# A change to a kernel

A Trainium2 kernel in raw Bass. Each change is traced through the code before it is run; then its result is given, and at the end why.

## The inputs

From the reference program:

~~~python
D_MODEL = 1024
BATCH = 1
SEQ = 256
DEPTH = 2
D_MIX = D_MODEL
GROUP_W = D_MIX // 4
MLA_HEADS = 4
MLA_NOPE = 64
MLA_ROPE = 32
MLA_V = GROUP_W // MLA_HEADS
MLA_Q_LORA = 192
MLA_KV_LORA = 128
ML_HEADS = 4
ML_DH = GROUP_W // ML_HEADS
ML_CHUNK = 64
SC_CH = GROUP_W
SC_WIDTH = 3
DF_HEADS = 4
DF_V = GROUP_W // DF_HEADS
DF_DK = DF_V // 2
Q_BLOCK = 128
ROPE_THETA = 10000.0
N_EXPERTS = 16
N_GROUPS = 4
E_PER_GROUP = N_EXPERTS // N_GROUPS
TOPK_GROUPS = 1
TOP_K = 2
D_EXPERT = 256
DN_ALPHA = (2 * DEPTH) ** 0.25
DN_BETA = (8 * DEPTH) ** -0.25
LN_EPS = 1e-5
RMS_EPS = 1e-6
IN_SIZES = (
    MLA_Q_LORA, MLA_KV_LORA, MLA_ROPE,
    GROUP_W, GROUP_W, GROUP_W, ML_HEADS, ML_HEADS, GROUP_W,
    SC_CH, SC_CH, SC_CH,
    2 * DF_HEADS * DF_DK, 2 * DF_HEADS * DF_DK, DF_HEADS * DF_V,
)
IN_COLS = sum(IN_SIZES)
kernel_name = "hybrid_mla_mlstm_conv_diffattn_grouped_moe"
_drawn_inputs = setup_inputs
def setup_inputs(seed: int = 0) -> dict:
    key = jax.random.key(seed)
    ks = iter(jax.random.split(key, 32))
    f32 = jnp.float32
    L = DEPTH
    def nrm(shape, scale):
        return jax.random.normal(next(ks), shape, f32) * scale
    def gain(shape):
        return 1.0 + nrm(shape, 0.02)
    return {
        "x": nrm((BATCH, SEQ, D_MODEL), 1.0),
        "c": nrm((BATCH, D_MODEL), 1.0),
        "w_ada": nrm((L, D_MODEL, 6 * D_MODEL), 0.5 * D_MODEL ** -0.5),
        "b_ada": nrm((L, 6 * D_MODEL), 0.02),
        "w_in": nrm((L, D_MODEL, IN_COLS), D_MODEL ** -0.5),
        "mla_g_q": gain((L, MLA_Q_LORA)),
        "mla_g_kv": gain((L, MLA_KV_LORA)),
        "mla_w_uq": nrm((L, MLA_Q_LORA, MLA_HEADS * (MLA_NOPE + MLA_ROPE)), MLA_Q_LORA ** -0.5),
        "mla_w_ukv": nrm((L, MLA_KV_LORA, MLA_HEADS * (MLA_NOPE + MLA_V)), MLA_KV_LORA ** -0.5),
        "ml_b_i": nrm((L, ML_HEADS), 0.1),
        "ml_b_f": jnp.linspace(3.0, 6.0, ML_HEADS, dtype=f32)[None, :] + nrm((L, ML_HEADS), 0.1),
        "sc_w": nrm((L, SC_WIDTH, SC_CH), SC_WIDTH ** -0.5),
        "df_lq1": nrm((L, DF_DK), 0.1),
        "df_lk1": nrm((L, DF_DK), 0.1),
        "df_lq2": nrm((L, DF_DK), 0.1),
        "df_lk2": nrm((L, DF_DK), 0.1),
        "df_g": gain((L, DF_V)),
        "w_out": nrm((L, D_MIX, D_MODEL), DN_BETA * D_MIX ** -0.5),
        "ln1_g": gain((L, D_MODEL)),
        "ln1_b": nrm((L, D_MODEL), 0.02),
        "w_router": nrm((D_MODEL, N_EXPERTS), D_MODEL ** -0.5),
        "b_router": nrm((N_EXPERTS,), 0.01),
        "w1": nrm((L, N_EXPERTS, D_MODEL, D_EXPERT), D_MODEL ** -0.5),
        "w3": nrm((L, N_EXPERTS, D_MODEL, D_EXPERT), D_MODEL ** -0.5),
        "w2": nrm((L, N_EXPERTS, D_EXPERT, D_MODEL), DN_BETA * D_EXPERT ** -0.5),
        "ln2_g": gain((L, D_MODEL)),
        "ln2_b": nrm((L, D_MODEL), 0.02),
    }
def setup_inputs(seed=0):
    import zlib
    import numpy as np
    out = dict(_drawn_inputs(seed))
    spreads = {}
    factors = {'mla_g_q': 8.0,
     'mla_g_kv': 8.0,
     'mla_w_uq': 2.813,
     'ml_b_i': 3.382,
     'df_lq1': 5.457,
     'df_lk1': 4.554,
     'df_lq2': 8.0,
     'df_lk2': 6.02,
     'df_g': 8.0}
    for name, (base, spread) in spreads.items():
        noise = np.random.default_rng([zlib.crc32(name.encode()), seed]).standard_normal(out[name].shape)
        drawn = base * np.exp(spread * noise) if base else spread * noise
        out[name] = __import__('jax').numpy.asarray(drawn.astype(out[name].dtype))
    for name, factor in factors.items():
        out[name] = (out[name] * factor).astype(out[name].dtype)
    return out
~~~

## The kernel

This version passes the check below. Parts that the changes do not touch are left out, as marked.

~~~python
import math
from collections import namedtuple
from contextlib import ExitStack
import concourse.bass as bass
import numpy as np
from concourse import mybir
F32 = mybir.dt.float32
F32R = mybir.dt.float32r
BF16 = mybir.dt.bfloat16
I32 = mybir.dt.int32
ENG = mybir.EngineType
ALU = mybir.AluOpType
# ... lines 13 to 15 left out
D = 1024
S = 256
NT = S // P
KC = D // P
DEPTH = 2
# ... lines 21 to 24 left out
DK = 32
GW = 256
N_EXP, N_GRP = 16, 4
MOD_W = 32
F_EXP = 256
# ... lines 30 to 33 left out
W_IN_TILES = [(0, 256, "a"), (256, 96, "a2"), (2152, 256, "dq"), (2408, 256, "dk"), (2664, 256, "dv"),
              (1120, 264, "gates_o"), (864, 256, "mv"), (352, 256, "mq"), (608, 256, "mk"),
              (1384, 256, "cb"), (1640, 256, "cc"), (1896, 256, "ch")]
NW_IN = len(W_IN_TILES)
W_WIDTH = 264
W_HI = 3
# ... lines 40 to 46 stand in the diff
E_DOWN = (8, 9)
N_CHUNKS = 2 * N_EXP
E_WORDS = KC * F_EXP
ADA_W = 1024
# ... lines 51 to 68 stand in the diff
C_GQ, C_GKV, C_DFG, C_L, C_BI, C_BF, C_SC = 0, 192, 320, 384, 512, 513, 514
N_CUR = 520
K_COS, K_SIN, K_PRIO, K_LI = 0, 2 * ROPE, 4 * ROPE, 4 * ROPE + N_EXP
K_IOTA = K_LI + 2 * DEPTH
# ... lines 73 to 75 left out
MOE_SEMS = ("up_first silu_done h_ready h_turned ht_out yg_hi yg_lo turned_back from_act from_dve "
# ... lines 77 to 103 left out
def build(nc, a, out):
    ctx = ExitStack()
    with ctx:
# ... lines 107 to 110 left out
        bank = [ctx.enter_context(nc.psum_tensor(f"bank{i}", [P, 512], F32)) for i in range(8)]
# ... lines 112 to 132 left out
        gate_row = at("gate_row", [P, 2, D], gate_at)
# ... lines 134 to 150 left out
        ada_open = ada_ring + [at(f"ada_open{i}", [P, ADA_W], slots_at + 4 * slot_bytes + 4 * ADA_W * i)
                               for i in range(ADA_OPEN - ADA_SLOTS)]
        assert 4 * ADA_W * (ADA_OPEN - ADA_SLOTS) <= 3 * slot_bytes
        mod_acc = sb("mod_acc", [P, ADA_COLS])
# ... lines 155 to 165 left out
        c_col = sb("c_col", [P, KC])
# ... lines 167 to 214 left out
        ones = ident_mask[:, P:2 * P]
# ... lines 216 to 242 left out
        acc_zero = sem("acc_zero")
        acc_bias = sem("acc_bias")
        acc_bias_rest = sem("acc_bias_rest")
# ... lines 246 to 248 left out
        chunk_done, down_done = sem("chunk_done"), sem("down_done")
        ada_in_sem = [sem(f"ada_loaded{i}") for i in range(ADA_OPEN)]
        ada_free = sem("ada_free")
# ... lines 252 to 258 left out
        acc_first = sem("acc_first")
        acc_rest = sem("acc_rest")
        acc_last = sem("acc_last")
        mod_cols = sem("mod_cols")
        mcol_ready = sem("mcol_ready")
        var_ready = sem("var_ready")
# ... lines 265 to 273 left out
        z_out = sem("z_out")
# ... lines 275 to 290 left out
        qk_ready = sem("qk_ready")
        qk_t = sem("qk_t")
        qT_out = sem("qT_out")
        kT_out = sem("kT_out")
        lam_dots = sem("lam_dots")
        lam_exp = sem("lam_exp")
        rows_g = sem("rows_g")
        rows_g_out = sem("rows_g_out")
        cols2 = sem("cols2")
        s_done = sem("s_done")
        max_ready = sem("max_ready")
        p_act = sem("p_act")
        p_dve = sem("p_dve")
# ... lines 304 to 308 left out
        y_ready = sem("y_ready")
# ... lines 310 to 323 left out
        to_slot_ready = sem("to_slot_ready")
        sorted_done = sem("sorted_done")
# ... lines 326 to 338 stand in the diff
            "xn_hi_ready": 2, "xn_lo_ready": 2, "to_slot_ready": 1, "sorted_done": 8, "us_hi_out": 8,
            "us_diff": 8, "us_lo_out": 8, "gates_ready": 1, "e_hi_ready": N_CHUNKS, "e_lo_ready": N_CHUNKS, "chunk_done": N_CHUNKS,
            "down_done": N_EXP, "w_free": W_TILES,
        }
        def layer_view(l):
            def nth(of, n):
                return of, l * per_layer[of.name] + n
            return nth
# ... lines 347 to 351 left out
        for l in range(DEPTH):
            loads = [(("w", l, n), w_slot(l, n), 16) for n in range(W_TILES)]
            loads += [(("up", l, c), E_RAW[c % len(E_RAW)], 32) for c in range(N_CHUNKS)]
            loads += [(("down", l, e), E_DOWN[e % 2], 16) for e in range(N_EXP)]
            for what, slot, amount in loads:
                in_slot[slot] += amount
                arrivals[what] = slot_in[slot], in_slot[slot]
# ... lines 359 to 361 left out
        def _(sp):
            sp.dma_start(c_col[:], a["c"].rearrange("b (p k) -> (b p) k", k=KC)).then_inc(c_in, 16)
# ... lines 364 to 372 stand in the diff
                    slot, before = w_slot(l, n), layer_view(l - 1)
                    if slot in E_RAW:
                        sp.wait_ge(*before(chunk_done, max(c for c in range(N_CHUNKS) if E_RAW[c % len(E_RAW)] == slot) + 1))
                    else:
                        sp.wait_ge(*(before(down_done, N_EXP - 1) if slot == E_DOWN[0] else before(moe_done, 2 * NT)))
                elif n < NW_IN and n >= len(W_RAW[l]):
                    sp.wait_ge(*Y(w_free, n - len(W_RAW[l]) + 1))
                elif n >= NW_IN:
                    sp.wait_ge(*Y(w_free, max(q for q in range(NW_IN) if w_slot(l, n) in (w_slot(l, q), w_high(l, q))) + 1))
                if n < NW_IN:
                    c0, width, _ = W_IN_TILES[n]
                    src = a["w_in"].rearrange("l (p k) n -> l p k n", k=KC)[l, :, :, c0:c0 + width]
                else:
                    width = D // W_OUT_TILES
                    c0 = (n - NW_IN) * width
                    src = a["w_out"].rearrange("l (k p) n -> l p k n", p=P)[l, :, :, c0:c0 + width]
                sp.dma_start(w_ring[w_slot(l, n)][:, :, 0:width], src).then_inc(slot_in[w_slot(l, n)], 16)
# ... lines 390 to 396 stand in the diff
            sp.dma_start(b_rt[:], a["b_router"].unsqueeze(0).to_broadcast([P, N_EXP])).then_inc(const_in, 16)
            def load_up(l, c):
                Y = layer_view(l)
                slot, e, h = E_RAW[c % len(E_RAW)], c // 2, c % 2
                if c >= len(E_RAW):
                    sp.wait_ge(*Y(chunk_done, c - len(E_RAW) + 1))
                dst = e_ring[slot][:].rearrange("p (q k f) -> p q k f", q=2, f=F_EXP)
                for q, name in enumerate(("w1", "w3")):
                    sp.dma_start(dst[:, q, :, :], a[name].rearrange("l e (p k) f -> l e p k f", k=KC)[
                        l, e, :, h * KC // 2:(h + 1) * KC // 2, :]).then_inc(slot_in[slot], 16)
            def load_down(l, e):
                if e >= 2:
                    sp.wait_ge(*layer_view(l)(down_done, e - 1))
# ... lines 410 to 420 stand in the diff
                    load_w(l, 0)
# ... lines 422 to 446 stand in the diff
        @block.gpsimd
        def _(pool):
            nc.gpsimd.memset(mod_acc[:, 0:2 * D], 0.0).then_inc(acc_zero, 1)
            nc.gpsimd.memset(mod_acc[:, 2 * D:], 0.0).then_inc(acc_zero, 1)
# ... lines 451 to 457 left out
            def root(n, cols):
                pool.wait_ge(*Y(var_ready, n))
# ... lines 460 to 465 left out
                entry_root(t + 1, t)
# ... lines 467 to 485 stand in the diff
                        entry_root(NT * (l + 1) + (t + 1), t)
        @block.scalar
        def _(act):
            act.wait_ge(acc_zero, 1)
            act.dma_start(mod_acc[0:1, 0:2 * D], a["b_ada"][0:1, 0:2 * D]).then_inc(acc_bias, 16)
            act.wait_ge(c_in, 16)
            nc.scalar.activation(c_col[:], c_col[:], ACT.Silu).then_inc(c_ready, 1)
            act.wait_ge(acc_zero, 2)
            act.dma_start(mod_acc[0:1, 2 * D:], a["b_ada"][0:1, 2 * D:]).then_inc(acc_bias_rest, 16)
            def high_part(l, n):
                Y = layer_view(l)
                act.wait_ge(*arrivals["w", l, n])
                slot = w_high(l, n)
                if n >= W_HI:
                    act.wait_ge(*Y(z_done, 2 * (n - W_HI) + 2))
                elif l > 0:
                    last = max(c for c in range(N_CHUNKS) if E_HIGH[c % len(E_HIGH)] == slot)
# ... lines 503 to 506 left out
            def up_high(l, c):
                Y = layer_view(l)
                act.wait_ge(*arrivals["up", l, c])
                slot = E_HIGH[c % len(E_HIGH)]
# ... lines 511 to 515 left out
            def evict_x(first_bank, cols):
                for t in range(NT):
                    for k in range(KC if t == 0 and cols == 1 else KC // 2):
                        act.wait_ge(*Y(xt_done, (cols * NT + t) * KC + 4 * (k // 4) + 4))
                        act.wait_ge(*Y(mcol_ready, cols + 1))
                        c0 = (k % 4) * P
                        for dst in ((u_raw, u_hi) if cols == 0 else (uT,)):
                            ins = nc.scalar.activation(dst[:, k, t * P:(t + 1) * P],
                                                       bank[first_bank + 2 * t + k // 4][:, c0:c0 + P], ACT.Identity,
                                                       bias=mcol[:, cols, 0, k:k + 1], scale=mcol[:, cols, 1, k:k + 1])
                        ins.then_inc(ut_act, 1)
            for l in range(DEPTH):
                Y, M = layer_view(l), moe_sems[l]
                high_part(l, 0)
# ... lines 530 to 535 stand in the diff
                    param(cur[:, c0:c0 + n], a[name][l:l + 1, :].to_broadcast([P, n]))
# ... lines 537 to 539 left out
                for q, name in enumerate(("df_lq1", "df_lk1", "df_lq2", "df_lk2")):
# ... lines 541 to 577 left out
                for n, (_, width, kind) in enumerate(W_IN_TILES):
# ... lines 579 to 596 left out
                    if n == 11:
# ... lines 598 to 603 stand in the diff
                nc.scalar.activation(nr_em[:, 1, :, :], bank[3][:, 8:16].rearrange("p (t h) -> p t h", t=NT), ACT.Exp,
                                     scale=-1.0)
                nc.scalar.activation(nr_em[:, 0, :, :], bank[3][:, 0:8].rearrange("p (t h) -> p t h", t=NT), ACT.Copy,
                                     scale=-1.0).then_inc(rows_out, 1)
                for t in range(NT):
# ... lines 609 to 622 stand in the diff
                        act.wait_ge(*Y(max_ready, m + 1))
# ... lines 624 to 627 left out
                        nc.scalar.activation(prob[:, m % 3, P:384], src[:, P:384], ACT.Exp, bias=nmax[:, m, 1:2],
                                             accum_out=ssum[:, m, 1:2]).then_inc(p_act, 1)
                    else:
# ... lines 631 to 634 left out
                        if h >= 2:
                            act.wait_ge(*Y(p_dve, h - 1))
# ... lines 637 to 639 left out
                for n, (b, c0) in enumerate(((4, 0), (5, 6), (6, 2))):
# ... lines 641 to 650 stand in the diff
                    act.wait_ge(*Y(xn_ready, t + 1))
                    nc.scalar.activation(xn_hi[:, t, :], xn[:, t, :], ACT.Copy).then_inc(xn_hi_ready, 1)
# ... lines 653 to 657 left out
                ln_load(1, "ln2_b")
# ... lines 659 to 672 stand in the diff
                    if step:
                        act.wait_ge(M.h_ready, step)
                    nc.scalar.activation(silu[:], bank[b][:, 0:F_EXP], ACT.Silu).then_inc(M.silu_done, 1)
# ... lines 676 to 681 stand in the diff
                        for half in range(2):
                            nc.scalar.activation(yg_hi[:, half * 512:(half + 1) * 512], bank[6 + half][:, :],
                                                 ACT.Copy).then_inc(M.yg_hi, 1)
# ... lines 685 to 690 stand in the diff
                        if 2 * e + 3 < N_CHUNKS:
                            up_high(l, 2 * e + 3)
                        if e % 4 == 0 and e > 0:
                            group_out(e // 4 - 1)
                        turned_out(e)
                        if 2 * e + 4 < N_CHUNKS:
                            up_high(l, 2 * e + 4)
                    group_out(N_GRP - 1)
                with act.If(crowded > 0):
                    for e in range(N_EXP):
                        act.wait_ge(M.up_first, e + 1)
                        silu_out(2 * e, 4)
# ... lines 703 to 708 stand in the diff
                        if 2 * e + 4 < N_CHUNKS:
                            up_high(l, 2 * e + 4)
                if l > DEPTH - 2:
                    for t in range(NT):
                        act.wait_ge(*Y(x_done, t + 1))
                        act.dma_start(out[0, t * P:(t + 1) * P, :], x_sb[:, t, :]).then_inc(out_done, 16)
# ... lines 715 to 731 stand in the diff
# ... lines 732 to 742 left out
            def evict_x(first_bank, cols, t):
                for k in range(KC // 2, KC):
                    dve.wait_ge(*Y(xt_done, (cols * NT + t + 1) * KC))
                    c0 = (k % 4) * P
# ... lines 747 to 769 left out
            def post_norm(t, gate, half_done, nth, ln_wait):
                for half in range(2):
                    half_done(t, half)
                    part = slice(half * 512, (half + 1) * 512)
# ... lines 774 to 801 left out
            def up_low(l, c):
                dve.wait_ge(*layer_view(l)(e_hi_ready, c + 1))
                slot = E_RAW[c % len(E_RAW)]
                V.tensor_tensor(e_lo[slot][:], e_ring[slot][:], e_hi[E_HIGH[c % len(E_HIGH)]][:].bitcast(F32),
                                ALU.subtract).then_inc(e_lo_ready, 1)
            for l in range(DEPTH):
                Y, M = layer_view(l), moe_sems[l]
                if l < 1:
# ... lines 810 to 818 stand in the diff
                    w_low(l, 1)
                dve.wait_ge(*Y(mod_cols, 1))
# ... lines 821 to 824 left out
                for t in range(NT):
                    evict_x(0, 0, t)
                    dve.wait_ge(*Y(ut_act, (t + 1) * KC // 2))
# ... lines 828 to 852 stand in the diff
                    for q, (c0, n) in enumerate(((0, Q_LORA), (Q_LORA, KV_LORA))):
                        z = zA[:, t, c0:c0 + n]
                        c1 = (2 * t + q) * Q_LORA
                        ins = V.tensor_tensor_reduce(out=t1[:, c1:c1 + n], in0=z, in1=z, scale=1.0 / n,
                                                     scalar=RMS_EPS, op0=ALU.mult, op1=ALU.add, accum_out=var[:, 2 * t + q:2 * t + q + 1])
                ins.then_inc(var_ready, 1)
                dve.wait_ge(*Y(var_ready, 1))
# ... lines 860 to 875 left out
                for q in range(2):
                    c0 = C_L + 2 * q * DK
# ... lines 878 to 914 left out
# ... lines 915 to 923 stand in the diff
                link(V.tensor_tensor(cuT[:, :, 2:S + 2], ccT, chT, ALU.mult))
                y = conv_y
                dve.wait_ge(*Y(qk_ready, 1))
# ... lines 927 to 1000 left out
                for m in range(NMAP + 2):
# ... lines 1002 to 1025 left out
                    if m == 12 + 2:
                        diff_out(1)
# ... lines 1028 to 1049 stand in the diff
                    V.tensor_tensor(xn_lo[:, t, :], xn[:, t, :], xn_hi[:, t, :].bitcast(F32), ALU.subtract).then_inc(xn_lo_ready, 1)
# ... lines 1051 to 1074 left out
                gst, get = gs.rearrange("p (t g) -> p t g", t=NT), ge.rearrange("p (t g) -> p t g", t=NT)
# ... lines 1076 to 1080 left out
                over, fits = rt[:, 251:252], rt[:, 252:253]
# ... lines 1082 to 1154 left out
                with dve.If(crowded < 1):
                    def group_out(g):
                        for half in range(2):
                            dve.wait_ge(M.yg_hi, 2 * g + half + 1)
                            part = slice(half * 512, (half + 1) * 512)
# ... lines 1160 to 1163 left out
                    for e in range(N_EXP):
                        hidden(e, gates_s[:, e:e + 1], 0 if e == 0 else 4)
                        if e == 0:
                            dve.wait_ge(M.turned_back, 2)
                            V.tensor_copy(from_slot[:, 1, :], bank[7][:, :]).then_inc(M.from_dve, 1)
                        if 2 * e + 3 < N_CHUNKS:
                            up_low(l, 2 * e + 3)
                        if e % 4 == 0 and e > 0:
# ... lines 1172 to 1178 stand in the diff
                    dve.wait_ge(*Y(gates_ready, 1))
                    for e in range(N_EXP):
                        for t in range(NT):
                            hidden(2 * e + t, gates[:, t, e:e + 1], 4)
                        if 2 * e + 3 < N_CHUNKS:
# ... lines 1184 to 1190 stand in the diff
                    post_norm(t, 1, lambda t, half: dve.wait_ge(*Y(moe_done, 2 * t + half + 1)), 7 + t,
                              lambda: dve.wait_ge(ln_in, 64 * l + 64)).then_inc(x_done, 1)
                    if l < DEPTH - 1:
# ... lines 1194 to 1200 left out
        def _(pe):
# ... lines 1202 to 1209 left out
            def mod_col(b, section, j):
                for k in range(KC):
                    cols = mod_acc[:, section * D + k:section * D + k + KC * (P - 1) + 1:KC]
                    c0 = (j * KC + k) * MOD_W
# ... lines 1214 to 1219 left out
            def turn_x(first_bank, t):
                for k in range(KC):
                    c0 = (k % 4) * P
                    pe.transpose(bank[first_bank + 2 * t + k // 4][:, c0:c0 + P], xn[:, t, k:k + KC * (P - 1) + 1:KC],
                                 ident).then_inc(xt_done, 1)
            def w_step(l, n, half):
# ... lines 1226 to 1228 left out
                hi, lo = w_hi[w_high(l, n)], w_lo[w_slot(l, n)]
# ... lines 1230 to 1237 left out
                for k in range(KC):
                    for q, (u, wt) in enumerate(((u_hi, hi), (u_hi, lo), (u_lo, hi))):
                        first, final = k == 0 and q == 0, k == KC - 1 and q == 2
# ... lines 1241 to 1296 left out
            def turn_qk():
                pe.wait_ge(*Y(qk_ready, 1))
# ... lines 1299 to 1301 left out
                for q, src in enumerate((qf, kf)):
                    for t in range(NT):
                        dst = bank[2 + t if q == 0 else t]
# ... lines 1305 to 1317 stand in the diff
            def scores(m):
                if m < 4:
                    q, k = qfT[:, m, :], kfT[:, m, :]
                    dst = bank[m % 4]
                    if m == 0:
                        pe.wait_ge(*Y(qT_out, 2))
                        pe.wait_ge(*Y(kT_out, 2))
# ... lines 1325 to 1360 left out
            def values(m):
                pe.wait_ge(*Y(pt_out, m + 1))
                pT = probT[:, m % 2, :]
                if m < 4:
                    v_ = [kvn[:, t, m * 2 * DV:(m + 1) * 2 * DV] for t in range(NT)]
                    at_col = m * 2 * DV
                elif m < 12:
                    j = m - 4
                    pair, q = divmod(j, 4)
                    v_ = [zD[:, t, 512 + pair * 2 * DV:512 + (pair + 1) * 2 * DV] for t in range(NT)]
                    at_col = q * 2 * DV - (DV if q >= 2 else 0)
                    if j == 0:
                        pe.wait_ge(*Y(y_ready, 1))
                    if j == 4:
                        pe.wait_ge(*Y(o_read, NT))
                else:
                    h = m - 12
                    v_ = [m_v[:, t, (h // 2) * 2 * DV:(h // 2 + 1) * 2 * DV] for t in range(NT)]
                    at_col = h * 2 * DV - (DV if h % 2 else 0)
                    if h == 0:
                        pe.wait_ge(*Y(o_read, 2 * NT))
                dst = [bank[6 + t][:, at_col:at_col + 2 * DV] for t in range(NT)]
                pe.matmul(dst[0], pT[:, 0:P], v_[0], start=True, stop=True)
                pe.matmul(dst[1], pT[:, P:S], v_[0], start=True, stop=False)
                pe.matmul(dst[1], pT[:, S:384], v_[1], start=False, stop=True).then_inc(pv_done, 1)
# ... lines 1386 to 1435 left out
            def sort_tokens():
                pe.wait_ge(*Y(xn_hi_ready, NT))
# ... lines 1438 to 1445 stand in the diff
                                           start=(q == 0 and t == 0), stop=(q == 1 and t == NT - 1))
                    mm.then_inc(sorted_done, 1)
            def expert_up(l, e, tile, b, step, first, done):
                if step > 1:
                    pe.wait_ge(M.h_ready, step)
# ... lines 1451 to 1455 left out
                for h in range(2):
                    c = 2 * e + h
                    hi, lo = [w[:].rearrange("p (q k f) -> p q k f", q=2, f=F_EXP)
# ... lines 1459 to 1518 left out
            for l in range(DEPTH):
                Y, M = layer_view(l), moe_sems[l]
# ... lines 1521 to 1539 left out
                        turn_rows()
# ... lines 1541 to 1547 stand in the diff
                    if 2 <= m < NMAP + 2:
                        turn_probs(m - 2)
                    if m >= 3:
                        values(m - 3)
# ... lines 1552 to 1556 left out
                for t in range(NT):
                    pe.wait_ge(*Y(xn_ready, t + 1))
                    turn_x(4, t)
                    if t == 0:
# ... lines 1561 to 1567 stand in the diff
                crowded = nc.values_load(path[0:1, 0:1], engines=[ENG.PE], min_val=0, max_val=1)
                with pe.If(crowded < 1):
# ... lines 1570 to 1573 left out
                    turn_hidden(0)
# ... lines 1575 to 1580 stand in the diff
                                pe.wait_ge(M.yg_hi, 2 * g)
                                pe.wait_ge(M.yg_lo, 2 * g)
                            else:
                                pe.wait_ge(M.from_act, 1)
                                pe.wait_ge(M.from_dve, 1)
# ... lines 1586 to 1591 stand in the diff
                with pe.If(crowded > 0):
                    for e in range(N_EXP):
                        for t in range(NT):
                            step = 2 * e + t
# ... lines 1596 to 1605 stand in the diff
_INS = ["x", "c", "w_ada", "b_ada", "w_in", "mla_g_q", "mla_g_kv", "mla_w_uq", "mla_w_ukv", "ml_b_i", "ml_b_f",
# ... lines 1607 to 1621 left out
~~~

## The check

Each version is built for the chip and then run in the instruction-level simulator with its race detector on. The run must end, and the outputs must be finite and agree with the reference within bounds. A version can fail by a data race, a semaphore race, a deadlock, NaN or inf, wrong values, a read of memory that it has not written, or a refusal by the build. The simulator fills memory that was never written with NaN and refuses most reads of bytes that still belong to an earlier tile. The race detector takes semaphore waits and drains, with what follows from them, as order. Queue order serves between TensorE's matmuls and transposes, except in the row-tile case below; on another engine it does not order a compute instruction's write after an earlier compute instruction's read, whatever the distance. It also counts as data races, when nothing orders them, two engines on one PSUM bank and 32-partition quadrant, reads included; two matmuls from different row tiles of one tiling mode into one bank and quadrant; and two Pool instructions in which different Q7 cores both read or both write the same 16 partitions, the cores being counted from each operand's start partition. A wait on an engine's compute instruction covers its earlier compute instructions. Most reads of SBUF or PSUM bytes last written under another tensor's name are refused, padding included.

## Change 1, to the kernel above

~~~diff
--- before.py
+++ after.py
@@ -40,7 +40,7 @@
 W_OUT_TILES = 4
 W_TILES = NW_IN + W_OUT_TILES
 N_SLOTS = 10
-W_RAW = ((0, 1, 2, 3), (6, 7, 3, 8, 4, 5, 9))
+W_RAW = ((0, 1, 2, 3), (6, 7, 3, 8, 9))
 W_HIGH = ((7, 8, 9), (2, 0, 1))
 E_RAW = (4, 5, 6, 7, 3)
 E_HIGH = (0, 1, 2)
@@ -51,18 +51,37 @@
 ADA_SLOTS = 3
 ADA_OPEN = 9
 ADA_COLS = 6 * D
-ADA_TILES = KC * ADA_COLS // ADA_W
-ADA_FIRST = KC * 2 * D // ADA_W
-ADA_BETWEEN = {n: range(2 * (n - 1), 2 * n if n < NW_IN - 1 else ADA_TILES - ADA_FIRST) for n in range(1, NW_IN)}
-ADA_REST = [(k, m) for k in range(KC) for m in (2, 3, 4)] + [(k, 5) for k in range(KC)]
-ADA_INNER = 3 * KC
-OPEN_ROUNDS = -(-ADA_TILES // ADA_OPEN)
-assert DEPTH == 2 and ADA_TILES % ADA_OPEN == ADA_SLOTS
-ADA_NEXT = [(k, m) for k in range(KC) for m in (0, 1, 2)] + [(k, m) for k in range(KC) for m in (3, 4, 5)]
-ADA_EARLY = 3 * KC
-ADA_STEP = 3
-ADA_AHEAD = 2
-ADA_STEPS = ADA_TILES // ADA_STEP
+ADA_EARLY = 8
+ADA_REUSED = 4
+def ada_tiles():
+    tiles = [(0, k, m, None) for k in range(KC) for m in (0, 1)]
+    begin = {"first": 0}
+    def add(name, more):
+        begin[name] = len(tiles)
+        tiles.extend(more)
+    nxt = [(1, k, m, ADA_SLOTS) for k in range(KC) for m in (0, 1)]
+    for l in range(DEPTH):
+        add(("rest", l), [(l, k, m, ADA_OPEN if l == 0 else ADA_SLOTS + ADA_REUSED) for k in range(KC) for m in (2, 3, 4)])
+        if l == 0:
+            add("next", nxt[:ADA_EARLY])
+        add(("last", l), [(l, k, 5, ADA_SLOTS) for k in range(KC)])
+        if l == 0:
+            add("next_late", nxt[ADA_EARLY:])
+    where, loads, newest, newest_section = [], [0] * ADA_OPEN, [None] * ADA_OPEN, {}
+    start = 0
+    for i, (l, k, m, ring) in enumerate(tiles):
+        ring = ring or ADA_OPEN
+        if i in begin.values() and i > 0 and ring != previous:
+            start = i
+        buf = (i - start) % ring
+        loads[buf] += 1
+        where.append((l, k, m, buf, loads[buf], newest[buf], newest_section.get((l, m))))
+        newest[buf], newest_section[l, m] = i, i
+        previous = ring
+    return where, begin
+ADA, ADA_AT = ada_tiles()
+ADA_FIRST, ADA_REST = 2 * KC, 3 * KC
+ADA_BETWEEN = {n: range(2 * (n - 1), 2 * n if n < NW_IN - 1 else ADA_REST) for n in range(1, NW_IN)}
 COUNTS = 64
 CAP = P
 N_ARENA = 11080
@@ -326,13 +345,13 @@
         us_hi_out, us_diff, us_lo_out = sem("us_hi_out"), sem("us_diff"), sem("us_lo_out")
         moe_sems = [MoeSems(*[sem(f"{name}_{n}") for name in MOE_SEMS]) for n in range(DEPTH)]
         per_layer = {
-            "scalar_chain": 1, "acc_first": 1, "acc_rest": 1, "acc_last": 1, "mod_cols": 1, "mcol_ready": 2, "var_ready": 8,
+            "scalar_chain": 1, "acc_first": 1, "acc_rest": 1, "acc_last": 1, "rows_g": 6, "rows_g_out": 6, "mod_cols": 1, "mcol_ready": 2, "var_ready": 8,
             "rstd_ready": 8, "xn_ready": 2, "xt_done": 32, "ut_act": 20, "ut_dve": 12, "hi_ready": 12,
             "lo_ready": 12, "u_split": 2, "z_done": 24, "z_out": 24, "lat_ready": 1, "lat_t": 2, "lat_act": 1,
             "lat_dve": 1, "gate_t": 1, "f_ready": 1, "lf_ready": 1, "rows_ready": 1, "rows_t": 1,
             "rows_out": 1, "proj_done": 4, "q_out": 2, "kv_out": 2, "d_roped": 1, "d_t": 2, "d_out": 2,
-            "qk_ready": 1, "qk_t": 4, "qT_out": 2, "kT_out": 2, "lam_dots": 1, "lam_exp": 1, "rows_g": 4,
-            "rows_g_out": 4, "cols2": 1, "s_done": 16, "max_ready": 12, "p_act": 12, "p_dve": 4,
+            "qk_ready": 1, "qk_t": 4, "qT_out": 2, "kT_out": 2, "lam_dots": 1, "lam_exp": 1,
+            "cols2": 1, "s_done": 16, "max_ready": 12, "p_act": 12, "p_dve": 4,
             "decay_ready": 4, "pt_done": 16, "pt_out": 16, "pv_done": 16, "o_read": 4, "y_ready": 3, "y_t": 3,
             "y_out_act": 3, "conv_ready": 1, "mix_done": 8, "ln1_used": 1, "logits": 2, "score_ready": 1,
             "moe_done": 4, "x_done": 2, "group_ready": 1, "ranks": 1, "path_ready": 1,
@@ -364,9 +383,13 @@
             sp.dma_start(x_sb[:], a["x"].rearrange("b (t p) d -> (b p) t d", p=P)).then_inc(x_in, 16)
             sp.dma_start(ident_mask[:], a["ident_mask"]).then_inc(ident_in, 16)
             ada = a["w_ada"].rearrange("l (p k) n -> l k p n", k=KC)
-            def load_ada(l, k, m, slot, nth):
-                sp.wait_ge(ada_free, nth + 1)
-                sp.dma_start(ada_open[slot][:], ada[l, k, :, m * ADA_W:(m + 1) * ADA_W]).then_inc(ada_in_sem[slot], 16)
+            def load_ada(i):
+                l, k, m, buf, _, before, _ = ADA[i]
+                if before is not None:
+                    sp.wait_ge(ada_free, before + 1)
+                if l > 0 and buf >= ADA_SLOTS:
+                    sp.wait_ge(*layer_view(l - 1)(chunk_done, N_CHUNKS))
+                sp.dma_start(ada_open[buf][:], ada[l, k, :, m * ADA_W:(m + 1) * ADA_W]).then_inc(ada_in_sem[buf], 16)
             def load_w(l, n):
                 Y = layer_view(l)
                 if l > 0 and n < len(W_RAW[l]):
@@ -390,7 +413,7 @@
             for n in range(ADA_FIRST):
                 if n == ADA_FIRST - 3:
                     load_w(0, 0)
-                load_ada(0, n // 2, n % 2, n % ADA_OPEN, n)
+                load_ada(n)
             sp.dma_start(const[:], a["const"]).then_inc(const_in, 16)
             sp.dma_start(head_sel[:], a["head_sel"]).then_inc(const_in, 16)
             sp.dma_start(w_rt[:], a["w_router"].rearrange("(p k) n -> p k n", k=KC)).then_inc(const_in, 16)
@@ -410,11 +433,6 @@
                 slot = E_DOWN[e % 2]
                 sp.dma_start(e_ring[slot][:].rearrange("p (c n) -> p c n", c=2),
                              a["w2"].rearrange("l e (c p) n -> l e p c n", p=P)[l, e]).then_inc(slot_in[slot], 16)
-            def load_next_ada(l, step):
-                if l < DEPTH - 1 and step < ADA_STEPS:
-                    for i in range(ADA_STEP * step, ADA_STEP * (step + 1)):
-                        k, m = ADA_NEXT[i]
-                        load_ada(l + 1, k, m, i % ADA_SLOTS, (l + 1) * ADA_TILES + ADA_OPEN - ADA_SLOTS + i)
             for l in range(DEPTH):
                 Y = layer_view(l)
                 if l > 0:
@@ -422,25 +440,27 @@
                 for n in range(1, W_TILES):
                     load_w(l, n)
                     if n in ADA_BETWEEN:
-                        if l < 1:
-                            for q in ADA_BETWEEN[n]:
-                                load_ada(0, *ADA_REST[q], (ADA_FIRST + q) % ADA_OPEN, ADA_FIRST + q)
-                if l == 0:
-                    sp.wait_ge(ada_free, ADA_OPEN + ADA_TILES)
+                        for q in ADA_BETWEEN[n]:
+                            load_ada(ADA_AT["rest", l] + q)
+                sp.wait_ge(ada_free, ADA_AT["rest", l] + ADA_REST)
                 sp.wait_ge(*Y(w_free, NW_IN))
                 for c in range(len(E_RAW) - 1):
                     load_up(l, c)
                 for e in range(2):
                     load_down(l, e)
-                for step in range(ADA_AHEAD):
-                    load_next_ada(l, step)
+                if l < DEPTH - 1:
+                    for i in range(ADA_EARLY):
+                        load_ada(ADA_AT["next"] + i)
                 sp.wait_ge(*Y(mix_done, 2 * W_OUT_TILES))
                 load_up(l, len(E_RAW) - 1)
                 for e in range(N_EXP):
                     for c in (2 * e + 5, 2 * e + 6):
                         if c < N_CHUNKS:
                             load_up(l, c)
-                    load_next_ada(l, ADA_AHEAD + e)
+                    if e < KC:
+                        load_ada(ADA_AT["last", l] + e)
+                    elif l < DEPTH - 1:
+                        load_ada(ADA_AT["next_late"] + e - KC)
                     if 2 <= e + 1 < N_EXP:
                         load_down(l, e + 1)
             sp.wait_ge(out_done, 16 * NT)
@@ -467,19 +487,18 @@
             for l in range(DEPTH):
                 Y, M = layer_view(l), moe_sems[l]
                 root(1, slice(0, 4))
+                if l < DEPTH - 1:
+                    pool.wait_ge(*Y(mcol_ready, 1))
+                    nc.gpsimd.memset(mod_acc[:, 0:2 * D], 0.0).then_inc(acc_zero, 1)
                 root(2, slice(0, 8))
-                if l < DEPTH - 1:
-                    pool.wait_ge(*Y(rows_g_out, 2))
-                    pool.wait_ge(*Y(y_ready, 3))
-                    nc.gpsimd.memset(mod_acc[:, 0:3 * D], 0.0).then_inc(acc_zero, 1)
                 for t in range(NT):
                     root(3 + 2 * t, slice(t, t + 1))
                     root(4 + 2 * t, slice(t, t + 1))
                 if l < DEPTH - 1:
                     pool.wait_ge(*Y(cols2, 1))
-                    pool.wait_ge(*Y(rows_g, 4))
-                    pool.wait_ge(*Y(to_slot_ready, 1))
-                    nc.gpsimd.memset(mod_acc[:, 3 * D:6 * D], 0.0).then_inc(acc_zero, 1)
+                    pool.wait_ge(*Y(rows_g, 6))
+                    pool.wait_ge(*Y(chunk_done, N_CHUNKS - 2))
+                    nc.gpsimd.memset(mod_acc[:, 2 * D:], 0.0).then_inc(acc_zero, 1)
                 for t in range(NT):
                     root(7 + t, slice(t, t + 1))
                     if l < DEPTH - 1:
@@ -530,6 +549,9 @@
                 high_part(l, 1)
                 evict_x(0, 0)
                 high_part(l, 2)
+                if l > 0:
+                    act.wait_ge(acc_zero, 2 * l + 2)
+                    act.dma_start(mod_acc[0:1, 2 * D:], a["b_ada"][l:l + 1, 2 * D:]).then_inc(acc_bias_rest, 16)
                 def param(dst, src):
                     act.dma_start(dst, src).then_inc(small_in, 16)
                 def row_param(c0, name, n):
@@ -598,6 +620,9 @@
                         d_out_all()
                 ln_load(0, "ln1_g")
                 ln_load(1, "ln1_b")
+                if l < DEPTH - 1:
+                    act.wait_ge(acc_zero, 2 * l + 3)
+                    act.dma_start(mod_acc[0:1, 0:2 * D], a["b_ada"][l + 1:l + 2, 0:2 * D]).then_inc(acc_bias, 16)
                 act.wait_ge(*Y(lam_dots, 1))
                 nc.scalar.activation(lam[:, 2:4], lam[:, 0:2], ACT.Exp).then_inc(lam_exp, 1)
                 act.wait_ge(*Y(rows_t, 1))
@@ -609,14 +634,12 @@
                     act.wait_ge(*Y(qk_t, t + 1))
                     nc.scalar.activation(qfT[:, :, t * P:(t + 1) * P],
                                          bank[2 + t][0:QK, :].rearrange("p (h s) -> p h s", h=NH), ACT.Copy).then_inc(qT_out, 1)
-                def gate_out(g):
-                    for half in range(2):
-                        act.wait_ge(*Y(rows_g, 2 * g + half + 1))
-                        nc.scalar.activation(gate_row[:, g, half * 512:(half + 1) * 512], bank[4 + half][:, :],
-                                             ACT.Copy).then_inc(rows_g_out, 1)
                 for m in range(NMAP):
                     if m == 2:
-                        gate_out(0)
+                        for half in range(2):
+                            act.wait_ge(*Y(rows_g, half + 1))
+                            nc.scalar.activation(gate_row[:, 0, half * 512:(half + 1) * 512], bank[4 + half][:, :],
+                                                 ACT.Copy).then_inc(rows_g_out, 1)
                     act.wait_ge(*Y(s_done, m + 1))
                     if m < 12:
                         src = bank[m % 4]
@@ -641,10 +664,6 @@
                     act.wait_ge(*Y(y_t, n + 1))
                     nc.scalar.activation(uT[:, c0:c0 + 2, :], bank[b][:, :].rearrange("p (c s) -> p c s", c=2),
                                          ACT.Copy).then_inc(y_out_act, 1)
-                if l < DEPTH - 1:
-                    after = l + 1
-                    act.wait_ge(acc_zero, 2 * l + 3)
-                    act.dma_start(mod_acc[0:1, 0:3 * D], a["b_ada"][after:after + 1, 0:3 * D]).then_inc(acc_bias, 16)
                 for c in range(len(E_HIGH)):
                     up_high(l, c)
                 def norm_high(t):
@@ -659,14 +678,10 @@
                 act.wait_ge(*Y(logits, NT))
                 nc.scalar.activation(score[:], bank[0][:, 0:NT * N_EXP].rearrange("p (t e) -> p t e", t=NT),
                                      ACT.Sigmoid).then_inc(score_ready, 1)
-                gate_out(1)
                 for k in range(KC):
                     act.wait_ge(*Y(sorted_done, k + 1))
                     nc.scalar.activation(us_hi[:, k, :], bank[k][:, :], ACT.Identity, bias=mcol[:, 1, 0, k:k + 1],
                                          scale=mcol[:, 1, 1, k:k + 1]).then_inc(us_hi_out, 1)
-                if l < DEPTH - 1:
-                    act.wait_ge(acc_zero, 2 * l + 4)
-                    act.dma_start(mod_acc[0:1, 3 * D:6 * D], a["b_ada"][after:after + 1, 3 * D:6 * D]).then_inc(acc_bias, 16)
                 act.wait_ge(*Y(path_ready, 1))
                 crowded = nc.values_load(path[0:1, 0:1], engines=[ENG.Activation], min_val=0, max_val=1)
                 def silu_out(step, b):
@@ -676,6 +691,12 @@
                 def turned_out(step):
                     act.wait_ge(M.h_turned, step + 1)
                     nc.scalar.activation(hT[:], bank[5][:, 0:F_EXP], ACT.Copy).then_inc(M.ht_out, 1)
+                def gate_out(e):
+                    q = e - KC - 2
+                    if 0 <= q < 4:
+                        act.wait_ge(*Y(rows_g, q + 3))
+                        nc.scalar.activation(gate_row[:, 1, q * 256:(q + 1) * 256], bank[5][:, 256:512],
+                                             ACT.Copy).then_inc(rows_g_out, 1)
                 with act.If(crowded < 1):
                     def group_out(g):
                         act.wait_ge(*Y(down_done, 4 * g + 4))
@@ -685,6 +706,7 @@
                     for e in range(N_EXP):
                         act.wait_ge(*Y(chunk_done, 2 * e + 2))
                         silu_out(e, 0 if e == 0 else 4)
+                        gate_out(e)
                         if e == 0:
                             act.wait_ge(M.turned_back, 1)
                             nc.scalar.activation(from_slot[:, 0, :], bank[6][:, :], ACT.Copy).then_inc(M.from_act, 1)
@@ -703,6 +725,7 @@
                         turned_out(2 * e)
                         act.wait_ge(*Y(chunk_done, 2 * e + 2))
                         silu_out(2 * e + 1, 4)
+                        gate_out(e)
                         if 2 * e + 3 < N_CHUNKS:
                             up_high(l, 2 * e + 3)
                         turned_out(2 * e + 1)
@@ -715,17 +738,19 @@
             act.wait_ge(out_done, 16 * NT)
         @block.vector
         def _(dve):
-            nc.vector.sem_inc(ada_free, ADA_OPEN)
             V = nc.vector
             chain = [0]
             def link(ins):
                 chain[0] += 1
                 ins.then_inc(v, 1)
                 dve.wait_ge(v, chain[0])
-            def ada_step(slot, slot_round, k_col, m):
-                dve.wait_ge(ada_in_sem[slot], 16 * slot_round)
+            def ada_step(i):
+                l, k, m, buf, nth, _, before = ADA[i]
+                dve.wait_ge(ada_in_sem[buf], 16 * nth)
+                if before is not None:
+                    dve.wait_ge(ada_free, before + 1)
                 part = mod_acc[:, m * ADA_W:(m + 1) * ADA_W]
-                V.scalar_tensor_tensor(out=part, in0=ada_open[slot][:], scalar=k_col, in1=part,
+                V.scalar_tensor_tensor(out=part, in0=ada_open[buf][:], scalar=c_col[:, k:k + 1], in1=part,
                                        op0=ALU.mult, op1=ALU.add).then_inc(ada_free, 1)
             dve.wait_ge(ident_in, 16)
             V.tensor_copy(im_bf[:], ident_mask[:]).then_inc(im_ready, 1)
@@ -810,9 +835,7 @@
                     dve.wait_ge(c_ready, 1)
                     dve.wait_ge(acc_bias, 16)
                     for n in range(ADA_FIRST):
-                        if n >= 2:
-                            dve.wait_ge(ada_free, ADA_OPEN + n - 1)
-                        ada_step(n % ADA_OPEN, n // ADA_OPEN + 1, c_col[:, n // 2:n // 2 + 1], n % 2)
+                        ada_step(n)
                 if l == 0:
                     dve.drain().then_inc(acc_first, 1)
                     w_low(l, 0)
@@ -828,25 +851,16 @@
                     dve.wait_ge(*Y(ut_dve, (t + 1) * KC // 2))
                     low_part(t)
                 def ada_rest(lo, hi):
-                    if l < 1:
-                        if lo == 0:
-                            dve.wait_ge(acc_bias_rest, 16)
-                        for q in range(lo, hi):
-                            n = ADA_FIRST + q
-                            back = 3 if q < ADA_INNER else 1
-                            if q >= 3:
-                                dve.wait_ge(ada_free, ADA_OPEN + n - back + 1)
-                            k, m = ADA_REST[q]
-                            ada_step(n % ADA_OPEN, n // ADA_OPEN + 1, c_col[:, k:k + 1], m)
+                    if lo == 0:
+                        dve.wait_ge(acc_bias_rest, 16 * (l + 1))
+                    for q in range(lo, hi):
+                        ada_step(ADA_AT["rest", l] + q)
                 if l > 0:
                     w_low(l, 1)
                 w_low(l, 2)
                 ada_rest(0, 4)
                 w_low(l, 3)
                 ada_rest(4, 6)
-                if l > 0:
-                    dve.drain().then_inc(acc_rest, 1)
-                    nc.vector.sem_inc(acc_last, 1)
                 dve.wait_ge(small_in, 16 * 14 * (l + 1))
                 dve.wait_ge(*Y(z_out, 4))
                 for t in range(NT):
@@ -915,9 +929,8 @@
                 qpe = qf[:, :, :].rearrange("p t (h c) -> p t h c", h=NH)[:, :, :, NOPE:QK]
                 dve.wait_ge(*Y(d_roped, 1))
                 rotate(qpe, qpe, NH).then_inc(qk_ready, 1)
-                ada_rest(23, ADA_INNER)
-                if l < 1:
-                    dve.drain().then_inc(acc_rest, 1)
+                ada_rest(23, ADA_REST)
+                dve.drain().then_inc(acc_rest, 1)
                 dve.wait_ge(*Y(z_out, 24))
                 dve.wait_ge(*Y(z_done, 24))
                 V.memset(cuT[:, :, 0:2], 0.0)
@@ -1028,22 +1041,17 @@
                         diff_y()
                 dve.wait_ge(*Y(p_dve, NH))
                 mlstm_y()
-                if l < 1:
-                    ada_rest(ADA_INNER, ADA_TILES - ADA_FIRST)
-                    dve.drain().then_inc(acc_last, 1)
-                def next_ada(step):
-                    if l < DEPTH - 1 and step < ADA_STEPS:
-                        base = ADA_OPEN + (l + 1) * ADA_TILES
-                        for i in range(ADA_STEP * step, ADA_STEP * (step + 1)):
-                            k, m = ADA_NEXT[i]
-                            if i == 0:
-                                dve.wait_ge(acc_bias, 32)
-                            if i == ADA_EARLY:
-                                dve.wait_ge(acc_bias, 48)
-                            dve.wait_ge(ada_free, base + max(0, i - 2))
-                            ada_step(i % ADA_SLOTS, OPEN_ROUNDS + i // ADA_SLOTS + 1, c_col[:, k:k + 1], m)
-                for step in range(ADA_AHEAD):
-                    next_ada(step)
+                if l < DEPTH - 1:
+                    dve.wait_ge(acc_bias, 16 * (l + 2))
+                    for i in range(ADA_EARLY):
+                        ada_step(ADA_AT["next"] + i)
+                def ada_beside(e):
+                    if e < KC:
+                        ada_step(ADA_AT["last", l] + e)
+                        if e == KC - 1:
+                            dve.drain().then_inc(acc_last, 1)
+                    elif l < DEPTH - 1:
+                        ada_step(ADA_AT["next_late"] + e - KC)
                 def norm_low(t):
                     dve.wait_ge(*Y(xn_hi_ready, t + 1))
                     dve.wait_ge(*Y(xt_done, (NT + t + 1) * KC))
@@ -1172,7 +1180,7 @@
                             group_out(e // 4 - 1)
                         if 2 * e + 4 < N_CHUNKS:
                             up_low(l, 2 * e + 4)
-                        next_ada(ADA_AHEAD + e)
+                        ada_beside(e)
                     group_out(N_GRP - 1)
                 with dve.If(crowded > 0):
                     nc.vector.sem_inc(v, 1)
@@ -1184,7 +1192,7 @@
                             up_low(l, 2 * e + 3)
                         if 2 * e + 4 < N_CHUNKS:
                             up_low(l, 2 * e + 4)
-                        next_ada(ADA_AHEAD + e)
+                        ada_beside(e)
                 if l < DEPTH - 1:
                     dve.drain().then_inc(acc_first, 1)
                 for t in range(NT):
@@ -1305,13 +1313,21 @@
                         for h in range(NH):
                             mm = pe.transpose(dst[0:QK, h * P:(h + 1) * P], src[:, t, h * QK:(h + 1) * QK], ident)
                         mm.then_inc(qk_t, 1)
-            def gate_rows(section):
-                pe.wait_ge(*(Y(acc_rest, 1) if section == 2 else Y(acc_last, 1)))
+            def gate_rows():
+                pe.wait_ge(*Y(acc_rest, 1))
+                pe.wait_ge(*Y(z_out, 24))
                 for half in range(2):
-                    pe.wait_ge(*Y(z_out, 24))
-                    c0 = section * D + half * 512
+                    c0 = 2 * D + half * 512
                     pe.matmul(bank[4 + half][:, :], ones, mod_acc[:, c0:c0 + 512], start=True,
                               stop=True).then_inc(rows_g, 1)
+            def gate_rows_2(e, fits):
+                q = e - KC - 2
+                if 0 <= q < 4:
+                    if q == 0:
+                        pe.wait_ge(*Y(acc_last, 1))
+                    pe.wait_ge(M.ht_out, e if fits else 2 * e + 1)
+                    c0 = 5 * D + q * 256
+                    pe.matmul(bank[5][:, 256:512], ones, mod_acc[:, c0:c0 + 256], start=True, stop=True).then_inc(rows_g, 1)
             def columns_2():
                 mod_col(7, 3, 0)
                 mod_col(7, 4, 1).then_inc(cols2, 1)
@@ -1438,8 +1454,6 @@
                 pe.wait_ge(*Y(xn_lo_ready, NT))
                 pe.wait_ge(*Y(to_slot_ready, 1))
                 for k in range(KC):
-                    if k == 4:
-                        pe.wait_ge(*Y(rows_g_out, 4))
                     for q, part in enumerate((xn_hi, xn_lo)):
                         for t in range(NT):
                             mm = pe.matmul(bank[k][:, :], part[:, t, k:k + KC * (P - 1) + 1:KC], to_slot_r[:, t, :],
@@ -1541,7 +1555,7 @@
                 pe.wait_ge(*Y(z_out, 21))
                 turn_qk()
                 keep_warm(bank[4][:, :], 10)
-                gate_rows(2)
+                gate_rows()
                 for m in range(NMAP + 3):
                     if m < NMAP:
                         scores(m).then_inc(s_done, 1)
@@ -1561,7 +1575,6 @@
                         columns_2()
                 for t in range(NT):
                     router(t).then_inc(logits, 1)
-                gate_rows(5)
                 count_tokens()
                 sort_tokens()
                 pe.wait_ge(*Y(path_ready, 1))
@@ -1575,6 +1588,7 @@
                     for e in range(1, N_EXP):
                         if e > 1:
                             expert_up(l, e, e // 4, 4, e, True, True)
+                        gate_rows_2(e, True)
                         g, j = divmod(e - 1, 4)
                         if j == 0:
                             if g > 0:
@@ -1586,6 +1600,8 @@
                         expert_down(l, e - 1, e - 1, (6, 7), j == 0, j == 3, down_done)
                         if g > 0 and j == 0:
                             scatter(g - 1)
+                        if KC + 2 <= e < KC + 6:
+                            pe.wait_ge(*Y(rows_g_out, e - KC + 1))
                         turn_hidden(e)
                     expert_down(l, N_EXP - 1, N_EXP - 1, (6, 7), False, True, down_done)
                     scatter(N_GRP - 1)
@@ -1596,10 +1612,14 @@
                             if step:
                                 pe.wait_ge(M.h_ready, step)
                             expert_up(l, e, t, 4, step, t == 0, t == 1)
+                            if t == 1:
+                                gate_rows_2(e, False)
                             if step:
                                 q, r = divmod(step - 1, 2)
                                 expert_down(l, q, step - 1, (2 * r, 2 * r + 1), q == 0, q == N_EXP - 1,
                                             moe_done if q == N_EXP - 1 else down_done if r == 1 else None)
+                            if t == 1 and KC + 2 <= e < KC + 6:
+                                pe.wait_ge(*Y(rows_g_out, e - KC + 1))
                             turn_hidden(step)
                     expert_down(l, N_EXP - 1, 2 * N_EXP - 1, (2, 3), False, True, moe_done)
                     nc.tensor.sem_inc(down_done, 1)
~~~

### Trace

1. Hunks in order.
- Constants: `W_RAW[1]` loses slots 4 and 5. Table `ADA` replaces the old ada lists.
- `per_layer`: `rows_g` and `rows_g_out` go from 4 to 6.
- SP: `load_ada(i)` is driven by the table. "rest" loads run in both layers, "next" before the mix, "last" and "next_late" beside the experts.
- Pool: `mod_acc[:, 0:2D]` is cleared after `mcol_ready`, `2D:` after `rows_g` 6 and `chunk_done` 30.
- ACT: the two bias DMAs move, and `gate_out` moves into the expert loops, reading bank 5.
- DVE: the initial `sem_inc` goes, `ada_step(i)` and `ada_beside` arrive, and `acc_rest`/`acc_last` move.
- PE: `gate_rows`, `gate_rows_2` in bank 5 columns 256:512, and the `rows_g_out` 4 wait in `sort_tokens` is removed.

2. Table by hand. First is 0..15 and rest0 16..39, both with ring 9 and `start` 0. "next" is 40..47, last0 48..55, next_late 56..63, ring 3, `start` 40. rest1 is 64..87, ring 7, `start` 64. last1 is 88..95, ring 3, `start` 88. At i=0 the test `i > 0` stops before `previous` is read. SP issues 0..15, 16..39, 40..47, then e=0..7 gives 48..55 and e=8..15 gives 56..63, then 64..87 and 88..95. DVE consumes the same order, so `ada_free >= before + 1` names the right step and `16 * nth` counts each buffer's loads.

3. Buffer reuse. i=9 waits `ada_free` 1, the consumer of buffer 0. i=43 waits 41. i=64 takes buffer 0, last used by 61, and waits 62. i=88 takes buffer 0, last used by 85 (21 mod 7 = 0), and waits 86. Each buffer semaphore has one DMA in flight, as the Trainium skill's DMA page asks of shared semaphores.

4. Do rest1's buffers 3..6 overwrite live slots? They take 16384 bytes from slot 4's start. Slot bytes should be 8 * 264 * 4 = 8448, so they end inside slot 5 (16896). Layer 1's `W_RAW` no longer holds 4 or 5. Layer 0's expert chunks there are covered by `sp.wait_ge(*layer_view(l - 1)(chunk_done, N_CHUNKS))`. The next `load_up(1, 0)` waits `ada_free` 88. Layer 0's waits 40. Closed on both sides.

5. Do `w_in` loads still fit? With five slots, n=5 waits `w_free` 1 and reuses slot 6. The waits and `arrivals` use `w_slot`. The definition of `w_slot` for output tiles is left out; `load_up` fills slots 4..7 and `load_down` 8 and 9 before `mix_done`, which points to output tiles in 0..3. Slot 3 still has a user, q=7.

6. Can SP and DVE lock in layer 1? At n up to 10, SP loads up to q=2n-1, needing step 2n-8 done. At n=4, q=7 needs q=0, and DVE does 0..5 around `w_low(l, 3)`. At n=10, q=19 needs q=12 before `load_w(1, 11)`. The middle `ada_rest` calls are left out. The bound trails the loads by seven tiles, and printed calls keep pace at two per tile.

7. `mod_acc` columns 0:2D. Pool waits `mcol_ready` 1, which follows PE's `mod_cols`. The memset makes `acc_zero` 3; ACT waits `2 * l + 3` = 3 and makes `acc_bias` 32; DVE waits 16 * 2 = 32 before step 40. Ordered in a chain.

8. Columns 2D: onward. The old readers are `columns_2` (cols2) and the gate rows (`rows_g` 6). The old writers end at `acc_last`, on which the section 5 matmuls wait. The memset makes `acc_zero` 4; ACT in layer 1 waits 2 * 1 + 2 = 4 and makes `acc_bias_rest` 32; `ada_rest(0, 4)` waits 32. Meanwhile next_late writes only sections 0 and 1. No overlap.

9. DVE accumulation on one section. Steps 48 and 49 both add to section 5; 49 waits `ada_free` 49. Step 56 (section 0) has previous 46 and waits 47. For rest, the distance is three. The Trainium skill's Vector page says a pipeline drain is no visibility fence, but each dependent pair here has a semaphore wait.

10. Bank 5, uncrowded, e=10. `turn_hidden(9)` wrote 0:256, and ACT's `turned_out(9)` brings `ht_out` to 10. PE waits `M.ht_out, e` = 10, then writes 256:512, making `rows_g` 3. ACT's `gate_out(10)` waits q+3 = 3 and makes `rows_g_out` 3. PE waits e-KC+1 = 3 before `turn_hidden(10)`. At e=13 the figures are 6 and 6. The `expert_down` between them uses banks 6 and 7. The skill's PSUM rule about two engines on one bank and quadrant is kept. `start=True` clears the bits of the whole bank, but the other tenant is a transpose result already copied out.

11. Crowded, e=10, t=1: PE waits `ht_out` 21, reached by `turned_out(20)`. `expert_down` uses banks 0..3. ACT's `gate_out(10)` follows `silu_out(21)` and precedes `turned_out(21)`. The waits match.

12. Is there a circular wait? `acc_last` comes from DVE iteration 7, whose load needs SP iteration 7, `chunk_done` 16 and `down_done` up to 6. PE asks for it at e=10. ACT reaches `gate_out(e)` after `chunk_done` 2e+2, which PE increments before waiting. At e=13 PE needs `yg_hi` 6, produced by ACT at e=12. No cycle.

13. The removed `rows_g_out` 4 wait guarded bank 4 and 5 reads by the old second gate, which no longer happen there. The earlier tenants, `turn_x(4, t)`, are evicted to `uT` before the router can use them; the router's waits are left out.

14. `post_norm(t, 1)` reads `gate_row[:, 1]`. Part of `post_norm` is left out; a gate wait there, if there is one, could still name 4. The printed wait on `moe_done` covers it: PE passed `rows_g_out` 6 at e=13 before any final scatter or final accumulation, so all four quarters are ordered.

15. Layer 1 `acc_rest` is now a drain after its 24 steps, before `gate_rows` and `columns_2`. `acc_first` still comes after step 63. Operands are legal: ACT reads PSUM, and the fp32 matmul output is 256 columns in one bank.

16. Weighing. The riskiest new access is the gate matmul in bank 5 beside the hidden transpose, closed by `M.ht_out` and by the `rows_g_out` wait before `turn_hidden`. What remains open is the unseen interleaving of step 6 and hidden waits on the renumbered counts. No printed line leads to a failure, so a pass is forecast.

Verdict before the run: it passes the check (chance of passing: 80 in 100).

### Result

The version passed the check. It also gave the right result on a Trainium2 chip.

## Why change 1 passed

A near version failed with a data race:

~~~text
PsumBankConflict: PSUM bank conflict (core 0): PE WRITE(bank5) and the earlier Activation READ(bank5) both use PSUM bank 5, partitions 0-31, and nothing orders them: the earlier instruction is Activation instruction #199 and engine PE is only synchronized with Activation instructions through #197.
Prior Instruction I-1157 : ACT Activation wait:S[rows_g]>=3 out=[dt.float32@gate_row_113_set+1024:[[2048, 128], [1, 256]]] in=[dt.float32@bank5_set+256:[[512, 128], [1, 256]], 0, 1, 0] func=ActivationFunctionType.Copy  update:S[rows_g_out]++1
[cut]
~~~

From that version to this one (the hunks that bear on the fault; 3 others are left out):

~~~diff
--- before.py
+++ after.py
@@ -1321,11 +1321,10 @@
                     pe.matmul(bank[4 + half][:, :], ones, mod_acc[:, c0:c0 + 512], start=True,
                               stop=True).then_inc(rows_g, 1)
-            def gate_rows_2(e):
+            def gate_rows_2(e, fits):
                 q = e - KC - 2
                 if 0 <= q < 4:
                     if q == 0:
                         pe.wait_ge(*Y(acc_last, 1))
-                    else:
-                        pe.wait_ge(*Y(rows_g_out, q + 2))
+                    pe.wait_ge(M.ht_out, e if fits else 2 * e + 1)
                     c0 = 5 * D + q * 256
                     pe.matmul(bank[5][:, 256:512], ones, mod_acc[:, c0:c0 + 256], start=True, stop=True).then_inc(rows_g, 1)
@@ -1590,4 +1589,5 @@
                         if e > 1:
                             expert_up(l, e, e // 4, 4, e, True, True)
+                        gate_rows_2(e, True)
                         g, j = divmod(e - 1, 4)
                         if j == 0:
@@ -1601,5 +1601,6 @@
                         if g > 0 and j == 0:
                             scatter(g - 1)
-                        gate_rows_2(e)
+                        if KC + 2 <= e < KC + 6:
+                            pe.wait_ge(*Y(rows_g_out, e - KC + 1))
                         turn_hidden(e)
                     expert_down(l, N_EXP - 1, N_EXP - 1, (6, 7), False, True, down_done)
@@ -1612,10 +1613,12 @@
                                 pe.wait_ge(M.h_ready, step)
                             expert_up(l, e, t, 4, step, t == 0, t == 1)
+                            if t == 1:
+                                gate_rows_2(e, False)
                             if step:
                                 q, r = divmod(step - 1, 2)
                                 expert_down(l, q, step - 1, (2 * r, 2 * r + 1), q == 0, q == N_EXP - 1,
                                             moe_done if q == N_EXP - 1 else down_done if r == 1 else None)
-                            if t == 1:
-                                gate_rows_2(e)
+                            if t == 1 and KC + 2 <= e < KC + 6:
+                                pe.wait_ge(*Y(rows_g_out, e - KC + 1))
                             turn_hidden(step)
                     expert_down(l, N_EXP - 1, 2 * N_EXP - 1, (2, 3), False, True, moe_done)
~~~

The change is most exposed in bank 5. PE puts the second gate into columns 256:512 with `pe.matmul(bank[5][:, 256:512], ...)`. ACT copies those columns out, and `turn_hidden` writes the hidden transpose into the same bank. The checker's stated rule forbids PE and ACT on one bank and quadrant unless something orders them, and the Trainium skill's PSUM page calls this a hardware error even when the columns are disjoint.

Two waits separate the users. `pe.wait_ge(M.ht_out, e if fits else 2 * e + 1)` holds the gate matmul until the previous hidden copy is done. `pe.wait_ge(*Y(rows_g_out, e - KC + 1))` holds `turn_hidden` until the gate quarter is read.

The near version called `gate_rows_2(e)` directly before `turn_hidden` with no such second wait; the `rows_g_out` wait in its `gate_rows_2` came at the next quarter. The message names the ACT read that waits `rows_g` 3 and writes at `gate_row` offset 1024, which is q = 0. PE was synchronized only through #197, not #199. The PE write is likely the transpose at e = 10, since the next gate matmul already waited `rows_g_out` 3. The message does not name the branch that was running. The passing version adds the wait in both branches.

The trace in hindsight. The forecast was right. Steps 10 and 11 decided it: they found bank 5 as the risk and both waits that close it, with values 10, 3 and 6 in the uncrowded branch and 21 in the crowded one, which recount correctly. The table ranges in step 2, the reuse waits 1, 41, 62 and 86, and the 16384 bytes against 16896 also hold. 

Steps 5, 6, 13 and 14 rested partly on left-out lines: `w_slot` for output tiles, the middle `ada_rest` calls, the router's waits and part of `post_norm`. Step 4 inferred `slot_bytes`. The pass leaves no failure from these on the path that ran; which branch ran is not shown.

To carry over. When a matmul result is placed in spare columns of a PSUM bank that another engine evacuates, in the same quadrants, check both directions: its write must be ordered after the old tenant's read, and the first PE write into that bank and quadrant after those that the new read waits for must be ordered after the new read, in every branch.
